# A change to a kernel

A Trainium2 kernel in raw Bass. Each change is traced through the code before it is run; then its result is given, and at the end why.

## The inputs

From the reference program:

~~~python
D_MODEL = 1024
BATCH = 1
SEQ = 512
DEPTH = 2
N_A_LAYERS = DEPTH // 2
N_B_LAYERS = DEPTH - N_A_LAYERS
EPS = 1e-6
A_HEADS = 8
A_DK = 128
A_DV = 256
A_QK_W = A_HEADS * A_DK
A_V_W = A_HEADS * A_DV
A_CONV_CH = 2 * A_QK_W + A_V_W
A_IN_W = A_CONV_CH + A_V_W + 2 * A_HEADS
CONV_W = 4
CHUNK = 64
B_Q_HEADS = 32
B_KV_HEADS = 4
B_GROUP = B_Q_HEADS // B_KV_HEADS
B_HD = 64
B_W = B_Q_HEADS * B_HD
B_KV_W = B_KV_HEADS * B_HD
WINDOW = 128
BLOCK = 128
N_BUCKETS = 32
MAX_DIST = 128
N_MIXERS = 2
POOL_WINDOWS = (2, 4, 8, 16)
N_POOL_GROUPS = len(POOL_WINDOWS)
POOL_GROUP_DIM = D_MODEL // N_POOL_GROUPS
CONV_KERNEL = 31
D_FF = ((8 * D_MODEL // 3 + 255) // 256) * 256
RMS_EPS = 1e-6
LN_EPS = 1e-5
FFN_RESIDUAL_WEIGHT = 0.5
N_POOL_LAYERS = len(range(0, DEPTH, N_MIXERS))
N_CONV_LAYERS = len(range(1, DEPTH, N_MIXERS))
_drawn_inputs = setup_inputs
def setup_inputs(seed=0):
    out = dict(first_inputs(seed))
    for name, value in second_inputs(seed + 1).items():
        if name != "x":
            out[name + "_2"] = value
    return out
def setup_inputs(seed=0):
    import zlib
    import numpy as np
    out = dict(_drawn_inputs(seed))
    spreads = {}
    factors = {'a_norm': 2.756,
     'a_o_gain': 4.891,
     'kv_norm': 8.0,
     'k_gain': 8.0,
     'b_norm': 8.0,
     'b_q_gain': 8.0,
     'b_sinks': 64.0,
     'pool_b_2': 200.0,
     'conv_b_pw1_2': 200.0,
     'conv_b_dw_2': 200.0,
     'conv_ln_b_2': 200.0,
     'conv_b_pw2_2': 200.0,
     'norm_g_2': 8.0,
     'ffn_w_in_2': 4.272,
     'ffn_w_out_2': 4.262,
     'pool_w_2': 2.956,
     'pool_scale_2': 32.184,
     'conv_w_pw1_2': 35.339,
     'conv_w_dw_2': 35.662,
     'conv_ln_g_2': 64.0,
     'conv_w_pw2_2': 26.998}
    for name, (base, spread) in spreads.items():
        noise = np.random.default_rng([zlib.crc32(name.encode()), seed]).standard_normal(out[name].shape)
        drawn = base * np.exp(spread * noise) if base else spread * noise
        out[name] = __import__('jax').numpy.asarray(drawn.astype(out[name].dtype))
    for name, factor in factors.items():
        out[name] = (out[name] * factor).astype(out[name].dtype)
    return out
~~~

## The kernel

This version passes the check below. Parts that the changes do not touch are left out, as marked.

~~~python
import math
from contextlib import ExitStack
import numpy as np
import concourse.bass as bass
from concourse import mybir
F32 = mybir.dt.float32
F32R = mybir.dt.float32r
ACT = mybir.ActivationFunctionType
ALU = mybir.AluOpType
P = 128
D = 1024
T = 512
KC = D // P
TC = T // P
A_HEADS, A_DK, A_DV, TAPS = 8, 128, 256, 4
# ... lines 16 to 19 left out
B_HEADS, B_KV, B_HD = 32, 4, 64
B_W, B_KV_W = B_HEADS * B_HD, B_KV * B_HD
WINDOW = 128
# ... lines 23 to 28 stand in the diff
PE_STEPS = 5
PE_TAPS = SHIFTS * PE_STEPS
POOL_PAD = 8
LEVELS = 5
BK = 32
TILE = 2048
# ... lines 35 to 37 left out
A_TILES = "IIII" + A_BODY * (A_PAIRS - 2) + "IIIIII" + "IIFFOO"
B_STEPS = B_HEADS // 4
B_TILES = "II" + "IIO" * (B_STEPS - 1) + "O"
FF_TILES = "II" + "IIO" * (FF_STEPS - 1) + "O"
TILES = A_TILES + "II" + B_TILES
T_KV = len(A_TILES)
T_B = T_KV + 2
T_FF = [len(TILES)]
TILES += FF_TILES
T_POOL = len(TILES)
# ... lines 48 to 54 left out
T_PW2 = len(TILES)
TILES += "O" * 4
# ... lines 57 to 62 stand in the diff
def in_before(t):
    return 2 * TILES[:t].count("I") + 8 * TILES[:t].count("F")
def out_before(t):
    return 8 * (TILES[:t].count("O") + TILES[:t].count("P"))
def pairs_before(t):
    return TILES[:t].count("O") + TILES[:t].count("F")
def at(f, t, i, period):
    return f(t) if i is None else i * (f(t + period) - f(t)) + f(t)
class Marks:
    def __init__(self, sem, names):
        self.sem, self.names = sem, names
        self.n, self.pos, self.next = len(names), {x: k for k, x in enumerate(names)}, 0
        assert len(self.pos) == self.n
    def begin(self, eng, done=0):
        if done < self.n:
            eng.sem_inc(self.sem, self.n - done)
        self.next = -done
    def done(self, name, ins):
        assert self.names[self.next % self.n] == name, (name, self.names[self.next % self.n])
        self.next += 1
        ins.then_inc(self.sem, 1)
    def wait(self, eng, name, i=0):
        eng.wait_ge(self.sem, i * self.n + (self.n + self.pos[name] + 1))
    def before(self, eng, name, i=0):
        eng.wait_ge(self.sem, i * self.n + (self.pos[name] + 1))
# ... lines 88 to 110 left out
def build(nc, x, a_norm, a_w_in, a_conv, a_A_log, a_dt_bias, a_o_gain, a_w_out, kv_norm, w_kv,
# ... lines 112 to 115 left out
    with ctx:
        def sb(name, shape, dt=F32, into=ctx):
            return into.enter_context(nc.sbuf_tensor(name, shape, dt))
# ... lines 119 to 124 stand in the diff
        w_hi = sb("w_hi", [P, 2, TILE], F32R)
        w_lo = sb("w_lo", [P, 2, TILE], F32R)
        a_hi = sb("a_hi", [P, 2, 2, T], F32R)
        a_lo = sb("a_lo", [P, 2, 2, T], F32R)
# ... lines 129 to 147 left out
        NORM_COLS = 7 * T
        B_COLS = 15688
        with ExitStack() as s:
            n_sq = sb("n_sq", [P, 2, T], into=s)
            n_sum = sb("n_sum", [P, T], into=s)
            n_rb = sb("n_rb", [P, T], into=s)
            n_rstd = sb("n_rstd", [P, T], into=s)
            n_h = sb("n_h", [P, 2, T], into=s)
# ... lines 156 to 204 left out
        with ExitStack() as s:
            sb("below_q", [P, NORM_COLS + 4 * T + 2 * T + T + TC * B_HD + P + 2 * 4 * 2 * P + 9 * 8], into=s)
# ... lines 207 to 215 stand in the diff
            sb("above_b", [P, B_COLS - 4 * T - 4 * TC * 256 - KC - P], into=s)
            band = sb("band", [P, 4, TC, P + 2 * POOL_PAD], into=s)
# ... lines 218 to 225 left out
        with ExitStack() as s:
            sb("below_out", [P, NORM_COLS], into=s)
# ... lines 228 to 233 stand in the diff
        ps = ctx.enter_context(nc.psum_tensor("ps", [P, 8, T], F32))
        raw_loaded = [sem("raw_loaded0"), sem("raw_loaded1")]
        hi_done = sem("hi_done")
        lo_done = sem("lo_done")
        chunk_done = sem("chunk_done")
        in_free = sem("in_free")
        out_free = sem("out_free")
        pair_ready = sem("pair_ready")
        a_hi_ready = sem("a_hi_ready")
# ... lines 243 to 261 left out
        SQUARES_LEFT = {POOL_STAT: (6, 7), 4: (6, 7), LAST_STAT: (7,)}
# ... lines 263 to 268 left out
        def col(name, k):
            c = PARAMS[name] + k
            return cols[:, c:c + 1]
        def cols256(w, c):
            return w[:, c].rearrange("(k p) n -> p k n", p=P)
        def rows256(w, r):
            return w[r, :].rearrange("(k p) n -> p k n", p=P)
        def load(sp, t, src, i=None, period=0):
            sp.wait_ge(lo_done, at(lambda u: u - 2 + SPLIT_CREDIT + 1, t, i, period))
            n = 1024 if len(src.shape) == 3 and src.shape[1] == 2 else 256
            dst = w_raw[:, t % 2].rearrange("p (k n) -> p k n", n=n)
            sp.dma_start(dst, src).then_inc(raw_loaded[t % 2], 16)
        def round_tile(act, t, i=None, period=0):
# ... lines 282 to 291 stand in the diff
                pe.wait_ge(h_ready, h_from + k + 1)
                for c in range(2):
                    w, dst = slice(k * 256 + c * P, k * 256 + c * P + P), ps[:, banks[c]]
# ... lines 295 to 297 left out
                    if k == KC - 1:
                        ins.then_inc(chunk_done, 1)
# ... lines 300 to 303 left out
        def products(dst, terms):
            for k, (wh, wl, xh, xl) in enumerate(terms):
                last = k == len(terms) - 1
                nc.tensor.matmul(dst, wh, xh, start=(k == 0), stop=False)
                nc.tensor.matmul(dst, wh, xl, start=False, stop=False)
# ... lines 309 to 315 stand in the diff
                bank = 2 * ((in_before(t) // 2) % 2)
                pe.wait_ge(in_free, at(in_before, t, i, period) + (IN_CREDIT if all_free else IN_CREDIT - 2))
                if h_from is not None:
                    arriving(pe, h_from, wh, wl, (bank, bank + 1), read, behind)
                    return
                for c in range(2):
                    terms = []
                    for k in range(KC):
                        w = slice(k * 256 + c * P, k * 256 + c * P + P)
                        terms.append((wh[:, w], wl[:, w], h_hi[:, k], h_lo[:, k]))
                    products(ps[:, bank + c], terms).then_inc(chunk_done, 1)
                    if c == 0 and between is not None:
# ... lines 328 to 341 stand in the diff
                src = ps[:, 4 + n % 4]
                if bias is not None:
                    ins = nc.vector.scalar_tensor_tensor(xT[:, n], src, col(bias, n), xT[:, n], ALU.add, ALU.add)
                else:
                    ins = nc.vector.scalar_tensor_tensor(xT[:, n], src, scale, xT[:, n], ALU.mult, ALU.add)
                ins.then_inc(out_free, 1)
                if stat is not None and n >= 2:
                    dve_sum(dve, stat, n - 1)
        def wait_chunk(eng, t, c, i=None, period=0):
            eng.wait_ge(chunk_done, at(chunks_before, t, i, period) + (c + 1 + CHUNK_CREDIT))
        def out_added(eng, t, n):
            eng.wait_ge(out_free, out_before(t) + n + 1 + OUT_CREDIT)
        def in_all_free(eng, t, i=None, period=0):
            eng.wait_ge(in_free, at(in_before, t, i, period) + IN_CREDIT)
        def out_all_free(eng, t, i=None, period=0):
            eng.wait_ge(out_free, at(out_before, t, i, period) + OUT_CREDIT)
        def act_squares(act, m, ready, src=None):
# ... lines 359 to 439 left out
        def dve_h(dve, m, q, gain, prev_tile=None):
# ... lines 441 to 456 left out
        def act_h(act, q, after={}):
# ... lines 458 to 462 left out
        def act_gained(act, m, q, t, gain, last=None):
# ... lines 464 to 497 left out
        ROWS = [slice(BK * n, BK * n + BK) for n in range(4)]
# ... lines 499 to 611 left out
            gates_dve.done("sp", v.tensor_tensor(g["t1"][:], g["t1"][:], g["t3"][:], ALU.add))
# ... lines 613 to 627 left out
        def gate_col(name, i, a):
            return gate[name][:, :, bass.ds(i * 2 + a, 1)]
        def pe_filler(pe, tiles, i=None, period=0, h_from=None):
# ... lines 631 to 637 stand in the diff
                        for _ in range(2 * KC):
                            yield
                        continue
                    if TILES[u] == "F":
                        pe.wait_ge(pair_ready, pairs_before(u) + 1)
                        buf = pairs_before(u) % 2
                        for n in range(8):
                            pe.wait_ge(in_free, in_before(u) + (n - 1 + IN_CREDIT))
# ... lines 646 to 965 left out
        def dve_pair(dve, t, src, i=None, period=0):
# ... lines 967 to 1069 left out
            a_dve.done("u1", v.tensor_tensor(pairs_of(binv_T, BK), mask8(LEVELS), pairs_of(binv_T, BK), ALU.subtract))
# ... lines 1071 to 1494 left out
        def dve_b(dve, j, pp):
# ... lines 1496 to 1559 left out
            else:
                add_chunks(dve, t_out, range(0, 2), i, NB)
# ... lines 1562 to 1602 stand in the diff
            round_tile(act, t + 2)
# ... lines 1604 to 1640 stand in the diff
            split_tile(dve, t + 2)
# ... lines 1642 to 1662 stand in the diff
                split_tile(dve, end + 1)
                dve_gained(dve, q, gain, lambda n: add_chunks(dve, end, (n,), scale=0.5))
            return ending
        def dve_ff_stat(dve, m):
            def ending(end):
                add_chunks(dve, end, range(0, 8), scale=0.5, stat=m)
            return ending
        pool_step, pool_biased, pool_zeroed = sem("pool_step"), sem("pool_biased"), sem("pool_zeroed")
        POOL_BANK = (0, 2, 6, 0)
        pool_consts = sem("pool_consts")
        pool_g_made, pool_g_out = sem("pool_g_made"), sem("pool_g_out")
        def gp_pool_consts(pool):
# ... lines 1675 to 1682 left out
            for g in range(4):
# ... lines 1684 to 1695 left out
                pool.wait_ge(pool_consts, n)
                step(pool.affine_select(out=band[:, g], in_=band[:, g], compare_op=ALU.is_ge, fill=0.0,
                                        base=half - POOL_PAD - 1, pattern=[[0, TC], [1, width_]],
                                        channel_multiplier=-1))
                pool.wait_ge(pool_consts, n)
                own = band[:, g, :, POOL_PAD:POOL_PAD + P]
                step(nc.gpsimd.tensor_tensor(own, own, ident[:].rearrange("p (o q) -> p o q", o=1)
                                             .to_broadcast([P, TC, P]), ALU.subtract))
            return n
# ... lines 1705 to 1711 stand in the diff
                    pe.wait_ge(pool_g_out, 1)
                for c in range(TC):
                    t = slice(c * P, c * P + P)
                    terms = []
# ... lines 1716 to 1720 left out
            def pooled(g):
                pe.wait_ge(pool_g_out, (1, 3, 3, 4)[g])
                for n in (2 * g, 2 * g + 1):
                    pe.wait_ge(out_free, out_before(T_POOL) + (n - 4 + OUT_CREDIT + 1))
# ... lines 1725 to 1731 left out
                    ins.then_inc(chunk_done, 1)
            pe.wait_ge(lo_done, T_POOL + 1 + SPLIT_CREDIT)
            in_all_free(pe, T_POOL)
            by_matrix(0)
            by_matrix(1)
# ... lines 1737 to 1743 stand in the diff
            pooled(1)
# ... lines 1745 to 1769 left out
            def add(n):
                wait_chunk(dve, T_POOL, n)
                dve.wait_ge(pool_biased, n + 1)
                v.scalar_tensor_tensor(xT[:, n], ps[:, 4 + n % 4], col("pool_scale", n), xT[:, n], ALU.mult,
                                       ALU.add).then_inc(out_free, 1)
                if n == 1:
                    split_tile(dve, T_POOL + 1)
# ... lines 1777 to 1789 left out
        glu_scratch = nc.dram_tensor("glu_scratch", [KC, P, GLU_W], F32, kind="Internal").ap()
# ... lines 1791 to 1839 left out
        ln_summed = sem("ln_summed")
# ... lines 1841 to 1847 stand in the diff
                nc.tensor.matmul(dst, wh[:, w], a_lo[:, buf, k], start=False, stop=False)
                ins = nc.tensor.matmul(dst, wl[:, w], a_hi[:, buf, k], start=False, stop=k == 1)
                if k == 1:
                    ins.then_inc(chunk_done, 1)
            pe.wait_ge(out_free, out_before(t) + OUT_CREDIT)
# ... lines 1853 to 1856 left out
            pe.wait_ge(pair_ready, pairs_before(t) + 1)
# ... lines 1858 to 1884 left out
        def act_glu(act, base, i=None):
# ... lines 1886 to 1933 left out
        def dve_glu(dve, base, i=None):
# ... lines 1935 to 2250 left out
        def gain_of(name, first=0):
            return lambda n: (name, first + n)
        block = ctx.enter_context(nc.Block())
        @block.sync
        def _(sp):
# ... lines 2256 to 2287 left out
            def ff(f):
                t, (l, k) = T_FF[f], FF_W[f]
# ... lines 2290 to 2301 stand in the diff
            ff(1)
# ... lines 2303 to 2313 left out
        def _(pool):
# ... lines 2315 to 2325 left out
                               ).then_inc(bias_loaded[pp], 16)
# ... lines 2327 to 2337 stand in the diff
            gp_sums(pool, 4)
# ... lines 2339 to 2347 left out
        def _(act):
# ... lines 2349 to 2369 left out
                    act_b(act, j, pp)
# ... lines 2371 to 2376 stand in the diff
            act_gained(act, 4, 5, T_POOL, gain_of("norm_g", 2 * KC), last=T_FF[1] + 1)
# ... lines 2378 to 2388 left out
        def _(dve):
# ... lines 2390 to 2405 left out
            with dve.Fori(0, B_KV - 1) as j:
                for pp in range(2):
# ... lines 2408 to 2421 stand in the diff
# ... lines 2422 to 2433 left out
            with pe.Fori(0, B_KV - 1) as j:
                for pp in range(2):
# ... lines 2436 to 2441 stand in the diff
# ... lines 2442 to 2451 left out
def kernel(**inputs):
# ... lines 2453 to 2458 left out
    for name in _INS:
        a = _np.ascontiguousarray(inputs[name])
        arrays[f"in_{name}_dram"] = a
        args.append(nc.dram_tensor(f"in_{name}_dram", a.shape, _mybir.dt.from_np(a.dtype), kind="ExternalInput").ap())
# ... lines 2463 to 2466 left out
~~~

## The check

Each version is built for the chip and then run in the instruction-level simulator with its race detector on. The run must end, and the outputs must be finite and agree with the reference within bounds. A version can fail by a data race, a semaphore race, a deadlock, NaN or inf, wrong values, a read of memory that it has not written, or a refusal by the build. The simulator fills memory that was never written with NaN and refuses most reads of bytes that still belong to an earlier tile. The race detector takes semaphore waits and drains, with what follows from them, as order. Queue order serves between TensorE's matmuls and transposes, except in the row-tile case below; on another engine it does not order a compute instruction's write after an earlier compute instruction's read, whatever the distance. It also counts as data races, when nothing orders them, two engines on one PSUM bank and 32-partition quadrant, reads included; two matmuls from different row tiles of one tiling mode into one bank and quadrant; and two Pool instructions in which different Q7 cores both read or both write the same 16 partitions, the cores being counted from each operand's start partition. A wait on an engine's compute instruction covers its earlier compute instructions. Most reads of SBUF or PSUM bytes last written under another tensor's name are refused, padding included.

## Change 1, to the kernel above

~~~diff
--- before.py
+++ after.py
@@ -23,6 +23,8 @@
 BUCKETS, MAX_DIST = 32, 128
 FF = 2816
 FF_STEPS = FF // 256
+HT = T // 2
+PLAIN = 2
 DW = 31
 DW_PAD = DW // 2
 SHIFTS = 4
@@ -57,6 +59,11 @@
 T_FF.append(len(TILES))
 TILES += FF_TILES
 CHUNKS = {"I": 2, "O": 8, "F": 8, "P": 8}
+def weight_slot(t):
+    f = sum(t > first + 4 for first in T_FF)
+    if f and t < T_FF[f - 1] + 2 + 3 * (FF_STEPS - 1):
+        return (T_FF[f - 1] + f - 1) % 2
+    return (t + f) % 2
 CHUNK_CREDIT, SPLIT_CREDIT, IN_CREDIT, OUT_CREDIT = 1, 2, 4, 8
 def chunks_before(t):
     return sum(CHUNKS[k] for k in TILES[:t])
@@ -119,6 +126,8 @@
         def sem(name):
             return ctx.enter_context(nc.semaphore(name))
         xT = sb("xT", [P, KC, T])
+        with ExitStack() as s:
+            mix_late = sb("mix_late", [P, 4, 4, 2, HT], F32R, into=s)
         h_hi = sb("h_hi", [P, KC, T], F32R)
         h_lo = sb("h_lo", [P, KC, T], F32R)
         w_raw = sb("w_raw", [P, 2, TILE])
@@ -207,9 +216,22 @@
             q_hi = sb("q_hi", [P, 2, 2, T], F32R, into=s)
             q_lo = sb("q_lo", [P, 2, T], F32R, into=s)
         with ExitStack() as s:
-            sb("below_c", [P, NORM_COLS], into=s)
-            f_gate = sb("f_gate", [P, 2, T], into=s)
+            sb("below_f", [P, NORM_COLS], into=s)
             f_hid = sb("f_hid", [P, 2, T], into=s)
+            mix_early = sb("mix_early", [P, 3, 4, 2, HT], F32R, into=s)
+            with ExitStack() as s2:
+                sb("below_m", [P, 4 * 2 * T], into=s2)
+                hs_b = sb("hs_b", [P, 4, T], into=s2)
+                mix_t3 = sb("mix_t3", [P, 4, HT], into=s2)
+                hs_a = sb("hs_a", [P, 4, T], into=s2)
+                mix_t2 = sb("mix_t2", [P, 4, HT], into=s2)
+            wg = sb("wg", [P, 7, 2, T], F32R, into=s)
+            wu = sb("wu", [P, 3, 2, T], F32R, into=s)
+        f_gate = n_h
+        mix_t4 = n_sq[:].rearrange("p a (b n) -> p (a b) n", n=HT)
+        mix_s1, mix_s2 = (x[:].rearrange("p (k n) -> p k n", n=P) for x in (n_sum, n_rb))
+        with ExitStack() as s:
+            sb("below_c", [P, NORM_COLS + 4 * T], into=s)
             pool_g = sb("pool_g", [P, 4, TC, 256], into=s)
             pool_bs = sb("pool_bs", [P, KC], into=s)
             pool_zero = sb("pool_zero", [P, P], F32R, into=s)
@@ -228,6 +250,7 @@
             y_tok = sb("y_tok", [P, TC, D], into=s)
         rel_scratch = nc.dram_tensor("rel_scratch", [B_HEADS, 3 * P], F32, kind="Internal").ap()
         rel_band = bass.AP(tensor=rel_scratch.tensor, offset=0, ap=[[3 * P, B_HEADS], [1, P], [1, 2 * P]])
+        band_scratch = nc.dram_tensor("band_scratch", [P, 4 * TC * (P + 2 * POOL_PAD)], F32, kind="Internal").ap()
         gate_scratch = nc.dram_tensor("gate_scratch", [2, A_HEADS, T], F32, kind="Internal").ap()
         gate_rows = [bass.AP(tensor=gate_scratch.tensor, offset=u * A_HEADS * T, ap=[[T, A_HEADS], [0, P], [1, T]])
                      for u in range(2)]
@@ -282,10 +305,10 @@
             act.wait_ge(raw_loaded[t % 2], at(lambda u: 16 * (u // 2 + 1), t, i, period))
             if t >= 2 or i is not None:
                 act.wait_ge(chunk_done, at(lambda u: chunks_before(u - 1) + CHUNK_CREDIT, t, i, period))
-            nc.scalar.activation(w_hi[:, t % 2], w_raw[:, t % 2], ACT.Copy).then_inc(hi_done, 1)
+            nc.scalar.activation(w_hi[:, weight_slot(t)], w_raw[:, t % 2], ACT.Copy).then_inc(hi_done, 1)
         def split_tile(dve, t, i=None, period=0):
             dve.wait_ge(hi_done, at(lambda u: u + 1, t, i, period))
-            nc.vector.tensor_tensor(w_lo[:, t % 2], w_raw[:, t % 2], w_hi[:, t % 2].bitcast(F32),
+            nc.vector.tensor_tensor(w_lo[:, weight_slot(t)], w_raw[:, t % 2], w_hi[:, weight_slot(t)].bitcast(F32),
                                     ALU.subtract).then_inc(lo_done, 1)
         def arriving(pe, h_from, wh, wl, banks, read=None, behind={}):
             for k in range(KC):
@@ -309,7 +332,7 @@
                 m = nc.tensor.matmul(dst, wl, xh, start=False, stop=last)
             return m
         def pe_tile(pe, t, i=None, period=0, h_from=None, all_free=False, between=None, read=None, behind={}):
-            kind, slot = TILES[t], t % 2
+            kind, slot = TILES[t], weight_slot(t)
             pe.wait_ge(lo_done, at(lambda u: u + 1 + SPLIT_CREDIT, t, i, period))
             wh, wl = w_hi[:, slot], w_lo[:, slot]
             if kind == "I":
@@ -328,14 +351,16 @@
                         between()
             else:
                 pe.wait_ge(pair_ready, at(lambda u: pairs_before(u) + 1, t, i, period))
-                buf = pairs_before(t) % 2
-                for n in range(8):
-                    pe.wait_ge(out_free, at(out_before, t, i, period) + (n - 4 + OUT_CREDIT + 1))
-                    terms = []
-                    for k in range(2):
-                        w = slice(k * D + n * P, k * D + n * P + P)
-                        terms.append((wh[:, w], wl[:, w], a_hi[:, buf, k], a_lo[:, buf, k]))
-                    products(ps[:, 4 + n % 4], terms).then_inc(chunk_done, 1)
+                pe_out(pe, t, range(8), i, period)
+        def pe_out(pe, t, ns, i=None, period=0):
+            wh, wl, buf = w_hi[:, weight_slot(t)], w_lo[:, weight_slot(t)], pairs_before(t) % 2
+            for n in ns:
+                pe.wait_ge(out_free, at(out_before, t, i, period) + (n - 4 + OUT_CREDIT + 1))
+                terms = []
+                for k in range(2):
+                    w = slice(k * D + n * P, k * D + n * P + P)
+                    terms.append((wh[:, w], wl[:, w], a_hi[:, buf, k], a_lo[:, buf, k]))
+                products(ps[:, 4 + n % 4], terms).then_inc(chunk_done, 1)
         def add_chunks(dve, t, ns, i=None, period=0, scale=1.0, bias=None, stat=None):
             for n in ns:
                 dve.wait_ge(chunk_done, at(chunks_before, t, i, period) + (n + 1 + CHUNK_CREDIT))
@@ -631,7 +656,7 @@
             def parts():
                 for u in tiles:
                     pe.wait_ge(lo_done, at(lambda w: w + 1 + SPLIT_CREDIT, u, i, period))
-                    wh, wl = w_hi[:, u % 2], w_lo[:, u % 2]
+                    wh, wl = w_hi[:, weight_slot(u)], w_lo[:, weight_slot(u)]
                     if h_from is not None and u == tiles[0]:
                         pe.wait_ge(in_free, in_before(u) + IN_CREDIT - 2)
                         arriving(pe, h_from, wh, wl, (0, 1))
@@ -1562,41 +1587,352 @@
                 split_tile(dve, t + 3, j, NB)
                 add_chunks(dve, t_out, range(2, 8), i, NB)
         f_silu, f_gated = sem("f_silu"), sem("f_gated")
+        band_stored, band_loaded = sem("band_stored"), sem("band_loaded")
+        MIX = (1, 2, 5, 6, 7, 3, 4)
+        MIX_SUMS = (5, 6, 7, 3)
+        STEPS = FF_STEPS - PLAIN
+        mix_sums, mix_hi, mix_lo = sem("mix_sums"), sem("mix_hi"), sem("mix_lo")
+        hs_made, hs_summed, hs_hi, hs_lo = sem("hs_made"), sem("hs_summed"), sem("hs_hi"), sem("hs_lo")
+        mix_pe = Marks(sem("mix_pe"), ["g1", "g2", "g5", "g6", "u1", "u2", "g7", "u6", "u5", "g3", "g4", "u7", "u3", "u4"])
+        mix_act = Marks(sem("mix_act"), ["p1g", "p5g", "u2g", "p1u", "u2u", "p5u", "s22", "s0", "s21"])
+        mix_dve = Marks(sem("mix_dve"), ["c11g", "c11u", "c22g", "c12g", "c22u", "h22", "c12u", "h0"])
+        MIX_BANK = {"g": {1: 0, 6: 0, 7: 0, 4: 0, 2: 1, 5: 3, 3: 3}, "u": {1: 2, 6: 2, 7: 2, 4: 2, 2: 1, 5: 1, 3: 1}}
+        def half_bank(b):
+            return ps[:, b, 0:HT]
+        def step_at(f, s):
+            return f * STEPS + s - PLAIN
+        def step_tile(f, s, u):
+            return T_FF[f] + 2 + 3 * (s - 1) + "guo".index(u)
+        def corner(t, r, c):
+            raw = w_raw[:, t % 2].rearrange("p (j k i n) -> p j i k n", j=2, i=2, n=P)
+            return raw[:, c, r]
+        def mix_weight(t, x):
+            return {1: lambda: corner(t, 0, 0), 2: lambda: corner(t, 0, 1), 5: lambda: mix_s1, 6: lambda: mix_s2,
+                    7: lambda: corner(t, 1, 0), 3: lambda: corner(t, 0, 1), 4: lambda: corner(t, 1, 1)}[x]()
+        def mix_slot(f, u, x):
+            q = MIX.index(x)
+            if u == "g":
+                parts = wg[:, q, 0], wg[:, q, 1]
+            elif q < 4:
+                w, c = 1 - weight_slot(T_FF[f]), slice(q * T, q * T + T)
+                parts = w_hi[:, w, c], w_lo[:, w, c]
+            else:
+                parts = wu[:, q - 4, 0], wu[:, q - 4, 1]
+            return [p.rearrange("p (k n) -> p k n", n=P) for p in parts]
+        def mix_input(x):
+            q = MIX.index(x)
+            return mix_early[:, q] if q < 3 else mix_late[:, q - 3]
+        def pe_mix(pe, f, s, u, x):
+            i, t, q = step_at(f, s), step_tile(f, s, u), MIX.index(x)
+            if q == 6:
+                pe.wait_ge(lo_done, t + 1 + SPLIT_CREDIT)
+            else:
+                pe.wait_ge(mix_lo, 6 * (2 * i + "gu".index(u)) + q + 1)
+            if s == PLAIN:
+                pe.wait_ge(hs_lo, 7 * f + q + 1)
+            name = f"{u}{x}"
+            if name == "g1":
+                in_all_free(pe, t)
+            elif x in (6, 7):
+                mix_act.wait(pe, f"{'p1' if x == 6 else 'u2'}{u}", i)
+            elif x == 3:
+                mix_act.wait(pe, f"p5{u}", i)
+            elif x == 4:
+                mix_dve.wait(pe, f"c22{u}", i)
+            elif name in ("u2", "u5"):
+                mix_dve.wait(pe, "c11g" if name == "u2" else "c11u", i)
+            wh, wl = mix_slot(f, u, x)
+            dst, src, first = half_bank(MIX_BANK[u][x]), mix_input(x), x in (1, 2, 5)
+            for k in range(4):
+                mm = lambda w, part, start, stop: nc.tensor.matmul(dst, w[:, k], src[:, k, part], start=start, stop=stop,
+                                                                   skip_group_check=not first)
+                ins = mm(wh, 0, first and k == 0, False)
+                if name == "u7" and k == 0:
+                    ins.then_inc(chunk_done, 4)
+                mm(wh, 1, False, False)
+                ins = mm(wl, 0, False, k == 3)
+            mix_pe.done(name, ins)
         def pe_ff(pe, f, m, q):
             t = T_FF[f]
             pe_tile(pe, t, h_from=8 * q, all_free=True)
             pe_sums(pe, m, t)
             pe_tile(pe, t + 1, between=lambda: pe_spread(pe, m))
-            with pe.Fori(0, FF_STEPS // 2) as i:
-                for r in range(2):
-                    for k in range(3):
-                        pe_tile(pe, t + 2 + 3 * r + k, i, 6)
+            for s in range(1, PLAIN):
+                for u in "guo":
+                    pe_tile(pe, step_tile(f, s, u))
+            for s in range(PLAIN, FF_STEPS):
+                for u, x in (("g", 1), ("g", 2), ("g", 5), ("g", 6), ("u", 1), ("u", 2), ("g", 7), ("u", 6), ("u", 5),
+                             ("g", 3), ("g", 4), ("u", 7)):
+                    pe_mix(pe, f, s, u, x)
+                to = step_tile(f, s, "o")
+                pe.wait_ge(lo_done, to + 1 + SPLIT_CREDIT)
+                pe.wait_ge(pair_ready, pairs_before(to) + 1)
+                pe_out(pe, to, range(0, 3))
+                pe_mix(pe, f, s, "u", 3)
+                pe_mix(pe, f, s, "u", 4)
+                pe_out(pe, to, range(3, 8))
             pe_tile(pe, t + 2 + 3 * (FF_STEPS - 1))
-        def f_count(f, s, c, i=None):
-            n = 2 * (FF_STEPS * f + s) + c + 1
-            return n if i is None else i * 4 + n
-        def ff_silu(act, t, c, i=None):
-            act.wait_ge(in_free, at(in_before, t, i, 6) + (c + 1 + IN_CREDIT))
+        def f_count(f, s, c):
+            return 2 * (PLAIN * f + s) + c + 1
+        def ff_silu(act, t, c):
+            act.wait_ge(in_free, in_before(t) + (c + 1 + IN_CREDIT))
             nc.scalar.activation(f_gate[:, c], f_gate[:, c], ACT.Silu).then_inc(f_silu, 1)
-        def gp_gated(pool, f, s, i=None):
+        def gp_gated(pool, f, s, c):
+            pool.wait_ge(f_silu, f_count(f, s, c))
+            nc.gpsimd.tensor_tensor(f_gate[:, c], f_gate[:, c], n_rstd[:], ALU.mult).then_inc(f_gated, 1)
+        def gp_step(pool, f, s, u):
+            tt, t, j = nc.gpsimd.tensor_tensor, step_tile(f, s, u), 2 * step_at(f, s) + "gu".index(u)
+            pool.wait_ge(raw_loaded[t % 2], 16 * (t // 2 + 1))
+            if j:
+                pool.wait_ge(mix_lo, 6 * (j - 1) + 3)
+            tt(mix_s1, corner(t, 1, 0), corner(t, 1, 1), ALU.add).then_inc(mix_sums, 1)
+            if j:
+                pool.wait_ge(mix_lo, 6 * (j - 1) + 4)
+            pool.wait_ge(mix_sums, 4 * j + 1)
+            tt(mix_s2, mix_s1, corner(t, 0, 0), ALU.subtract).then_inc(mix_sums, 1)
+            tt(corner(t, 1, 0), corner(t, 0, 0), corner(t, 1, 0), ALU.subtract).then_inc(mix_sums, 1)
+            pool.wait_ge(mix_lo, 6 * j + 2)
+            pool.wait_ge(mix_sums, 4 * j + 2)
+            tt(corner(t, 0, 1), corner(t, 0, 1), mix_s2, ALU.subtract).then_inc(mix_sums, 1)
+        def gp_ff(pool, f):
+            tt = nc.gpsimd.tensor_tensor
+            left, right = slice(0, HT), slice(HT, T)
             for c in range(2):
-                pool.wait_ge(f_silu, f_count(f, s, c, i))
-                nc.gpsimd.tensor_tensor(f_gate[:, c], f_gate[:, c], n_rstd[:], ALU.mult).then_inc(f_gated, 1)
-        def gp_ff(pool, f):
-            gp_gated(pool, f, 0)
-            with pool.Fori(0, FF_STEPS // 2) as i:
-                for r in range(2):
-                    gp_gated(pool, f, 1 + r, i)
-        def ff_round(act, f, t, i=None):
+                gp_gated(pool, f, 0, c)
+            pool.wait_ge(hs_made, 8 * f + 8)
+            tt(mix_t3[:], hs_b[:, :, right], hs_a[:, :, right], ALU.subtract).then_inc(hs_summed, 1)
+            pool.wait_ge(hs_summed, 4 * f + 1)
+            tt(hs_a[:, :, right], hs_a[:, :, right], hs_a[:, :, left], ALU.subtract).then_inc(hs_summed, 1)
+            gp_gated(pool, f, 1, 0)
+            pool.wait_ge(hs_summed, 4 * f + 2)
+            tt(mix_t2[:], hs_b[:, :, right], hs_a[:, :, right], ALU.subtract).then_inc(hs_summed, 1)
+            gp_gated(pool, f, 1, 1)
+            pool.wait_ge(hs_summed, 4 * f + 3)
+            tt(mix_t4, hs_b[:, :, left], mix_t2[:], ALU.subtract).then_inc(hs_summed, 1)
+            for s in range(PLAIN, FF_STEPS):
+                gp_step(pool, f, s, "g")
+                gp_step(pool, f, s, "u")
+        def ff_round(act, f, t):
             for c in range(2):
-                act.wait_ge(in_free, at(in_before, t, i, 6) + (c + 3 + IN_CREDIT))
-                buf = a_buf(f, t)
-                nc.scalar.activation(a_hi[:, buf, c], f_hid[:, c], ACT.Copy).then_inc(a_hi_ready, 1)
+                act.wait_ge(in_free, in_before(t) + (c + 3 + IN_CREDIT))
+                nc.scalar.activation(a_hi[:, a_buf(f, t), c], f_hid[:, c], ACT.Copy).then_inc(a_hi_ready, 1)
         def a_tile(f, t):
             s = (t - T_FF[f] + 1) // 3
             return T_FF[f] + 4 + 3 * s if s < FF_STEPS - 1 else T_FF[f] + 2 + 3 * (FF_STEPS - 1)
         def a_buf(f, t):
             return pairs_before(a_tile(f, t)) % 2
+        def act_mix(act, f, s, u, *xs):
+            i, t = step_at(f, s), step_tile(f, s, u)
+            j = 2 * i + "gu".index(u)
+            for x in xs:
+                q = MIX.index(x)
+                if q == 0:
+                    act.wait_ge(raw_loaded[t % 2], 16 * (t // 2 + 1))
+                if x in MIX_SUMS:
+                    act.wait_ge(mix_sums, 4 * j + MIX_SUMS.index(x) + 1)
+                mix_pe.before(act, f"{u}{x}", i)
+                if s == PLAIN and q >= 4:
+                    act.wait_ge(hs_lo, 7 * f + 7)
+                elif s == PLAIN and u == "u":
+                    act.wait_ge(chunk_done, chunks_before(step_tile(f, PLAIN - 1, "o")) + CHUNK_CREDIT)
+                nc.scalar.activation(mix_slot(f, u, x)[0], mix_weight(t, x), ACT.Copy).then_inc(hi_done if q == 6 else mix_hi, 1)
+        def dve_mix(dve, f, s, u, *xs):
+            t = step_tile(f, s, u)
+            j = 2 * step_at(f, s) + "gu".index(u)
+            for x in xs:
+                q = MIX.index(x)
+                if q == 6:
+                    dve.wait_ge(hi_done, t + 1)
+                else:
+                    dve.wait_ge(mix_hi, 6 * j + q + 1)
+                hi, lo = mix_slot(f, u, x)
+                nc.vector.tensor_tensor(lo, mix_weight(t, x), hi.bitcast(F32), ALU.subtract
+                                        ).then_inc(lo_done if q == 6 else mix_lo, 1)
+        HS = {1: lambda: hs_a[:, :, 0:HT], 2: lambda: hs_b[:, :, 0:HT], 5: lambda: hs_a[:, :, HT:T], 6: lambda: mix_t2[:],
+              7: lambda: mix_t3[:], 3: lambda: hs_b[:, :, HT:T], 4: lambda: mix_t4}
+        HS_SUM = {7: 1, 5: 2, 6: 3, 4: 4}
+        def act_hs(act, f, *xs):
+            for x in xs:
+                if x in HS_SUM:
+                    act.wait_ge(hs_summed, 4 * f + HS_SUM[x])
+                else:
+                    act.wait_ge(hs_made, 8 * f + 8)
+                if x == 6:
+                    act.wait_ge(chunk_done, chunks_before(step_tile(f, PLAIN - 1, "o")) + CHUNK_CREDIT)
+                nc.scalar.activation(mix_input(x)[:, :, 0], HS[x](), ACT.Copy).then_inc(hs_hi, 1)
+        def dve_hs(dve, f, *xs):
+            for x in xs:
+                dve.wait_ge(hs_hi, 7 * f + MIX.index(x) + 1)
+                into = mix_input(x)
+                nc.vector.tensor_tensor(into[:, :, 1], HS[x](), into[:, :, 0].bitcast(F32), ALU.subtract).then_inc(hs_lo, 1)
+        def mix_out_round(act, f, s):
+            t = step_tile(f, s, "o")
+            act.wait_ge(raw_loaded[t % 2], 16 * (t // 2 + 1))
+            act.wait_ge(chunk_done, chunks_before(t - 2) + CHUNK_CREDIT)
+            nc.scalar.activation(w_hi[:, weight_slot(t)], w_raw[:, t % 2], ACT.Copy).then_inc(hi_done, 1)
+        def act_step(act, f, s):
+            i, fn, m = step_at(f, s), nc.scalar.activation, mix_act.done
+            pe_done = lambda name: mix_pe.wait(act, name, i)
+            def weights(u, *xs, of=1):
+                if s + of < FF_STEPS:
+                    act_mix(act, f, s + of, u, *xs)
+            first = s == PLAIN
+            if not first:
+                mix_out_round(act, f, s)
+            pe_done("g1")
+            m("p1g", fn(f_gate[:, 0, 0:HT], half_bank(0), ACT.Copy))
+            if first:
+                weights("u", 5, 6, of=0)
+            else:
+                weights("g", 1, 2, 5)
+            pe_done("g5")
+            m("p5g", fn(f_gate[:, 1, HT:T], half_bank(3), ACT.Copy))
+            pe_done("g6")
+            m("u2g", fn(f_gate[:, 0, HT:T], half_bank(0), ACT.Copy))
+            if first:
+                weights("u", 7, of=0)
+            else:
+                weights("g", 6)
+            pe_done("u1")
+            act.wait_ge(pair_ready, pairs_before(step_tile(f, s, "o")) + 1)
+            m("p1u", fn(f_hid[:, 0, 0:HT], half_bank(2), ACT.Copy))
+            if first:
+                weights("u", 3, 4, of=0)
+                mix_out_round(act, f, s)
+            else:
+                weights("g", 7)
+            pe_done("u6")
+            m("u2u", fn(f_hid[:, 0, HT:T], half_bank(2), ACT.Copy))
+            pe_done("u5")
+            m("p5u", fn(f_hid[:, 1, HT:T], half_bank(1), ACT.Copy))
+            mix_dve.wait(act, "c22g", i)
+            m("s22", fn(f_gate[:, 1, HT:T], f_gate[:, 1, HT:T], ACT.Silu))
+            if first:
+                weights("g", 1, 2)
+            else:
+                weights("u", 1, 2, 5)
+            mix_dve.wait(act, "c12g", i)
+            m("s0", fn(f_gate[:, 0], f_gate[:, 0], ACT.Silu))
+            pe_done("g4")
+            m("s21", fn(f_gate[:, 1, 0:HT], half_bank(0), ACT.Silu))
+            if first:
+                weights("g", 5, 6, 7, 3, 4)
+                weights("u", 1, 2)
+            else:
+                weights("g", 3, 4)
+                weights("u", 6, 7)
+                weights("u", 3)
+            if s == FF_STEPS - 1:
+                round_tile(act, step_tile(f, s, "o") + 1)
+            buf = pairs_before(step_tile(f, s, "o") + (3 if s < FF_STEPS - 1 else 1)) % 2
+            mix_dve.wait(act, "h0", i)
+            fn(a_hi[:, buf, 0], f_hid[:, 0], ACT.Copy).then_inc(a_hi_ready, 1)
+            if not first:
+                weights("u", 4)
+            act.wait_ge(in_free, in_before(step_tile(f, s, "g")) + 4 + IN_CREDIT)
+            mix_dve.wait(act, "h22", i)
+            fn(a_hi[:, buf, 1], f_hid[:, 1], ACT.Copy).then_inc(a_hi_ready, 1)
+            if first:
+                weights("u", 5, 6, 7, 3, 4)
+        def dve_step(dve, f, s):
+            i, v, m = step_at(f, s), nc.vector, mix_dve.done
+            pe_done = lambda name: mix_pe.wait(dve, name, i)
+            act_done = lambda name: mix_act.wait(dve, name, i)
+            own = lambda name: mix_dve.wait(dve, name, i)
+            to = step_tile(f, s, "o")
+            gate = lambda r, c: f_gate[:, r, c * HT:c * HT + HT]
+            hid = lambda r, c: f_hid[:, r, c * HT:c * HT + HT]
+            def weights(u, *xs, of=1):
+                if s + of < FF_STEPS:
+                    dve_mix(dve, f, s + of, u, *xs)
+            def add(*ns):
+                add_chunks(dve, to, ns, scale=0.5)
+            first = s == PLAIN
+            if not first:
+                split_tile(dve, to)
+            pe_done("g2")
+            act_done("p1g")
+            m("c11g", v.tensor_tensor(gate(0, 0), half_bank(1), gate(0, 0), ALU.add))
+            if first:
+                weights("u", 5, 6, 7, of=0)
+            else:
+                weights("g", 1, 2, 5, 6)
+            pe_done("u2")
+            act_done("p1u")
+            m("c11u", v.tensor_tensor(hid(0, 0), half_bank(1), hid(0, 0), ALU.add))
+            if first:
+                weights("u", 3, 4, of=0)
+            pe_done("g7")
+            act_done("p5g")
+            m("c22g", v.tensor_tensor(gate(1, 1), half_bank(0), gate(1, 1), ALU.add))
+            if first:
+                split_tile(dve, to)
+            else:
+                weights("g", 7)
+                weights("u", 1, 2)
+            pe_done("g3")
+            act_done("u2g")
+            m("c12g", v.tensor_tensor(gate(0, 1), half_bank(3), gate(0, 1), ALU.add))
+            if first:
+                weights("g", 1, 2)
+            else:
+                weights("u", 5)
+                weights("g", 3, 4)
+            pe_done("u7")
+            act_done("p5u")
+            m("c22u", v.tensor_tensor(hid(1, 1), half_bank(2), hid(1, 1), ALU.add))
+            own("c22u")
+            act_done("s22")
+            m("h22", v.tensor_tensor(hid(1, 1), hid(1, 1), gate(1, 1), ALU.mult))
+            if first:
+                weights("g", 5, 6)
+            else:
+                weights("u", 6)
+            add(0)
+            if first:
+                weights("g", 7)
+            else:
+                weights("u", 7)
+            add(1, 2)
+            if s == FF_STEPS - 1:
+                split_tile(dve, to + 1)
+            pe_done("u3")
+            act_done("u2u")
+            m("c12u", v.tensor_tensor(hid(0, 1), half_bank(1), hid(0, 1), ALU.add))
+            own("c12u")
+            act_done("s0")
+            m("h0", v.tensor_tensor(f_hid[:, 0], f_hid[:, 0], f_gate[:, 0], ALU.mult))
+            if first:
+                weights("g", 3)
+            else:
+                weights("u", 3)
+            pe_done("u4")
+            act_done("s21")
+            v.tensor_tensor(hid(1, 0), half_bank(2), gate(1, 0), ALU.mult).then_inc(in_free, 4)
+            t_next = to + (3 if s < FF_STEPS - 1 else 1)
+            base, buf = pairs_before(t_next), pairs_before(t_next) % 2
+            def low(d):
+                dve.wait_ge(a_hi_ready, 2 * base + d + 1)
+                return v.tensor_tensor(a_lo[:, buf, d], f_hid[:, d], a_hi[:, buf, d].bitcast(F32), ALU.subtract)
+            low(0)
+            if first:
+                weights("g", 4)
+            else:
+                weights("u", 4)
+            add(3)
+            low(1).then_inc(pair_ready, 1)
+            if first:
+                weights("u", 1)
+            add(4)
+            if first:
+                weights("u", 2)
+            add(5)
+            if first:
+                weights("u", 5, 6)
+            add(6)
+            if first:
+                weights("u", 7, 3, 4)
+            add(7)
         def act_ff(act, f, m):
             t = T_FF[f]
             act_root(act, m)
@@ -1604,37 +1940,42 @@
             for c in range(2):
                 ff_silu(act, t, c)
             ff_round(act, f, t)
-            with act.Fori(0, FF_STEPS // 2) as i:
-                for r in range(2):
-                    u = t + 2 + 3 * r
-                    round_tile(act, u + 1, i, 6)
-                    ff_silu(act, u, 0, i)
-                    round_tile(act, u + 2, i, 6)
-                    ff_silu(act, u, 1, i)
-                    round_tile(act, u + 3, i, 6)
-                    ff_round(act, f, u, i)
+            u = t + 2
+            round_tile(act, u + 1)
+            ff_silu(act, u, 0)
+            if f == 0:
+                act.wait_ge(band_stored, 16)
+            act_hs(act, f, 1, 2)
+            round_tile(act, u + 2)
+            ff_silu(act, u, 1)
+            act_mix(act, f, PLAIN, "g", 1, 2)
+            act_hs(act, f, 5)
+            act_hs(act, f, 6, 7, 3, 4)
+            ff_round(act, f, u)
+            act_mix(act, f, PLAIN, "g", 5, 6, 7, 3, 4)
+            act_mix(act, f, PLAIN, "u", 1, 2)
+            for s in range(PLAIN, FF_STEPS):
+                act_step(act, f, s)
             end = t + 2 + 3 * (FF_STEPS - 1)
             if end + 1 < len(TILES):
                 round_tile(act, end + 1)
-        def ff_scale(dve, t, c, i=None):
-            wait_chunk(dve, t, c, i, 6)
+        def ff_scale(dve, t, c):
+            wait_chunk(dve, t, c)
             nc.vector.tensor_tensor(f_gate[:, c], ps[:, c], n_rstd[:], ALU.mult).then_inc(in_free, 1)
-        def ff_product(dve, f, t, s, i=None):
-            n = pairs_before(a_tile(f, t))
-            dve.wait_ge(pair_ready, n if i is None else i * 2 + n)
+        def ff_product(dve, f, t, s):
+            dve.wait_ge(pair_ready, pairs_before(a_tile(f, t)))
             for c in range(2):
-                wait_chunk(dve, t + 1, c, i, 6)
-                dve.wait_ge(f_gated, f_count(f, s, c, i))
+                wait_chunk(dve, t + 1, c)
+                dve.wait_ge(f_gated, f_count(f, s, c))
                 nc.vector.tensor_tensor(f_hid[:, c], f_gate[:, c], ps[:, 2 + c], ALU.mult).then_inc(in_free, 1)
-        def ff_pair(dve, f, t, i=None):
+        def ff_pair(dve, f, t):
             u = a_tile(f, t)
             base, buf = pairs_before(u), pairs_before(u) % 2
             for d in range(2):
-                n = 2 * base + d + 1
-                dve.wait_ge(a_hi_ready, n if i is None else i * 4 + n)
+                dve.wait_ge(a_hi_ready, 2 * base + d + 1)
                 ins = nc.vector.tensor_tensor(a_lo[:, buf, d], f_hid[:, d], a_hi[:, buf, d].bitcast(F32), ALU.subtract)
             ins.then_inc(pair_ready, 1)
-        def dve_ff(dve, f, m, ending):
+        def dve_ff(dve, f, m, gain, ending):
             t = T_FF[f]
             split_tile(dve, t + 1)
             dve_widen(dve, m)
@@ -1642,21 +1983,43 @@
             dve_copied(dve, m)
             for c in range(2):
                 ff_scale(dve, t, c)
+            if f == 0:
+                dve.wait_ge(band_stored, 16)
+            for n in range(KC):
+                into = (hs_a if n < 4 else hs_b)[:, n % 4]
+                nc.vector.scalar_tensor_tensor(into, xT[:, n], col(*gain(n)), n_rstd[:], ALU.mult, ALU.mult
+                                               ).then_inc(hs_made, 1)
             ff_product(dve, f, t, 0)
             ff_pair(dve, f, t)
-            with dve.Fori(0, FF_STEPS // 2) as i:
-                for r in range(2):
-                    u = t + 2 + 3 * r
-                    split_tile(dve, u + 1, i, 6)
-                    ff_scale(dve, u, 0, i)
-                    ff_scale(dve, u, 1, i)
-                    split_tile(dve, u + 2, i, 6)
-                    ff_product(dve, f, u, 1 + r, i)
-                    add_chunks(dve, u + 2, range(0, 2), i, 6, scale=0.5)
-                    split_tile(dve, u + 3, i, 6)
-                    add_chunks(dve, u + 2, range(2, 4), i, 6, scale=0.5)
-                    ff_pair(dve, f, u, i)
-                    add_chunks(dve, u + 2, range(4, 8), i, 6, scale=0.5)
+            u = t + 2
+            split_tile(dve, u + 1)
+            ff_scale(dve, u, 0)
+            dve_hs(dve, f, 1, 2)
+            ff_scale(dve, u, 1)
+            split_tile(dve, u + 2)
+            dve_mix(dve, f, PLAIN, "g", 1, 2)
+            dve_hs(dve, f, 5)
+            ff_product(dve, f, u, 1)
+            add = lambda *ns: add_chunks(dve, u + 2, ns, scale=0.5)
+            dve_hs(dve, f, 6)
+            add(0)
+            dve_hs(dve, f, 7)
+            add(1)
+            dve_hs(dve, f, 3)
+            add(2)
+            dve_hs(dve, f, 4)
+            add(3)
+            ff_pair(dve, f, u)
+            dve_mix(dve, f, PLAIN, "g", 5)
+            add(4)
+            dve_mix(dve, f, PLAIN, "g", 6, 7)
+            add(5)
+            dve_mix(dve, f, PLAIN, "g", 3, 4)
+            add(6)
+            dve_mix(dve, f, PLAIN, "u", 1, 2)
+            add(7)
+            for s in range(PLAIN, FF_STEPS):
+                dve_step(dve, f, s)
             ending(t + 2 + 3 * (FF_STEPS - 1))
         def dve_ff_next(dve, q, gain):
             def ending(end):
@@ -1705,7 +2068,7 @@
         POOL_CONSTS = 4 + sum((2 << g) - 1 for g in range(4)) + 4 * (TC + 2)
         def pe_pool(pe, q):
             mm = nc.tensor.matmul
-            wh, wl = w_hi[:, T_POOL % 2], w_lo[:, T_POOL % 2]
+            wh, wl = w_hi[:, weight_slot(T_POOL)], w_lo[:, weight_slot(T_POOL)]
             def by_matrix(g):
                 pe.wait_ge(h_ready, 8 * q + 2 * g + 2)
                 if g == 3:
@@ -1737,7 +2100,7 @@
             out_all_free(pe, T_POOL)
             pe_sums(pe, POOL_STAT, T_POOL, bank=4)
             by_matrix(2)
-            pe.wait_ge(pool_consts, POOL_CONSTS)
+            pe.wait_ge(band_loaded, 16)
             pe.wait_ge(pool_zeroed, 1)
             pooled(0)
             by_matrix(3)
@@ -1841,7 +2204,7 @@
         def pe_first_out(pe):
             t = T_PW2
             pe.wait_ge(lo_done, t + 1 + SPLIT_CREDIT)
-            wh, wl, buf = w_hi[:, t % 2], w_lo[:, t % 2], pairs_before(t) % 2
+            wh, wl, buf = w_hi[:, weight_slot(t)], w_lo[:, weight_slot(t)], pairs_before(t) % 2
             def half(n, k):
                 w, dst = slice(k * D + n * P, k * D + n * P + P), ps[:, 4 + n % 4]
                 nc.tensor.matmul(dst, wh[:, w], a_hi[:, buf, k], start=k == 0, stop=False)
@@ -2290,12 +2653,11 @@
                 w_in, w_out = ffn_w_in[l, k], ffn_w_out[l, k]
                 load(sp, t, cols256(w_in, slice(0, 256)))
                 load(sp, t + 1, cols256(w_in, slice(FF, FF + 256)))
-                with sp.Fori(0, FF_STEPS // 2) as i:
-                    for r in range(2):
-                        u = t + 2 + 3 * r
-                        load(sp, u, cols256(w_in, bass.ds(i * 512 + 256 * (r + 1), 256)), i, 6)
-                        load(sp, u + 1, cols256(w_in, bass.ds(i * 512 + (FF + 256 * (r + 1)), 256)), i, 6)
-                        load(sp, u + 2, rows256(w_out, bass.ds(i * 512 + 256 * r, 256)), i, 6)
+                for k in range(1, FF_STEPS):
+                    c = 256 * k
+                    load(sp, step_tile(f, k, "g"), cols256(w_in, slice(c, c + 256)))
+                    load(sp, step_tile(f, k, "u"), cols256(w_in, slice(FF + c, FF + c + 256)))
+                    load(sp, step_tile(f, k, "o"), rows256(w_out, slice(c - 256, c)))
                 load(sp, end_of(f), rows256(w_out, slice(FF - 256, FF)))
             ff(0)
             load(sp, T_POOL, pool_w[0].rearrange("g (k p) n -> p (g k) n", p=P))
@@ -2327,11 +2689,17 @@
             for pp in range(2):
                 bias_load(0, pp)
             assert gp_pool_consts(pool) == POOL_CONSTS
+            pool.wait_ge(pool_consts, POOL_CONSTS)
+            flat_band = band[:].rearrange("p g c q -> p (g c q)")
+            pool.dma_start(band_scratch, flat_band).then_inc(band_stored, 16)
             with pool.Fori(1, B_KV) as j:
                 for pp in range(2):
                     bias_load(j, pp)
             gp_sums(pool, 2)
             gp_ff(pool, 0)
+            pool.wait_ge(band_stored, 16)
+            mix_pe.wait(pool, "u4", STEPS - 1)
+            pool.dma_start(flat_band, band_scratch).then_inc(band_loaded, 16)
             pool.wait_ge(stat_ready, 3)
             nc.gpsimd.memset(pool_zero[:].bitcast(F32), 0.0).then_inc(pool_zeroed, 1)
             gp_sums(pool, POOL_STAT)
@@ -2371,6 +2739,7 @@
             for pp in range(2):
                 act_b(act, B_KV - 1, pp)
             act_gained(act, 2, 3, T_B_END - 1, gain_of("norm_g", 0), last=T_FF[0] + 1)
+            mix_act.begin(act)
             act_ff(act, 0, 2)
             act_gained(act, POOL_STAT, 4, end_of(0), gain_of("norm_g", KC), last=T_POOL + 1)
             act_pool(act, 4)
@@ -2408,14 +2777,15 @@
                     dve_b(dve, j, pp)
             for pp in range(2):
                 dve_b(dve, B_KV - 1, pp)
-            dve_ff(dve, 0, 2, dve_ff_next(dve, 4, gain_of("norm_g", KC)))
+            mix_dve.begin(dve)
+            dve_ff(dve, 0, 2, gain_of("norm_g", 0), dve_ff_next(dve, 4, gain_of("norm_g", KC)))
             dve_pool(dve, 5, gain_of("norm_g", 2 * KC))
-            dve_ff(dve, 1, 4, dve_ff_next(dve, 6, gain_of("norm_g", 3 * KC)))
-            dve_ff(dve, 2, 5, dve_ff_next(dve, 7, gain_of("norm_g", 4 * KC)))
+            dve_ff(dve, 1, 4, gain_of("norm_g", 2 * KC), dve_ff_next(dve, 6, gain_of("norm_g", 3 * KC)))
+            dve_ff(dve, 2, 5, gain_of("norm_g", 3 * KC), dve_ff_next(dve, 7, gain_of("norm_g", 4 * KC)))
             ln_dve.begin(dve)
             dve.sem_inc(taps_added, 2)
             dve_conv(dve, 7)
-            dve_ff(dve, 3, 8, dve_ff_stat(dve, 9))
+            dve_ff(dve, 3, 8, gain_of("norm_g", 5 * KC), dve_ff_stat(dve, 9))
             dve_last(dve, LAST_STAT)
         @block.tensor
         def _(pe):
@@ -2436,6 +2806,7 @@
                     pe_b(pe, j, pp)
             for pp in range(2):
                 pe_b(pe, B_KV - 1, pp)
+            mix_pe.begin(pe)
             pe_ff(pe, 0, 2, 3)
             pe_pool(pe, 4)
             pe_ff(pe, 1, 4, 5)
~~~

### Trace

1. The hunks in diff order.
 - Constants `HT`=256, `PLAIN`=2. `weight_slot` replaces `t % 2` for `w_hi`/`w_lo`.
 - `mix_late` is laid under `h_hi`/`h_lo`. New regions: `mix_early`, `hs_a`, `hs_b`, `mix_t2/3`, `wg`, `wu`. `f_gate`=`n_h`, `mix_t4`=`n_sq`, `mix_s1/s2`=`n_sum`/`n_rb`. `below_c` grows by 4T and there is a DRAM `band_scratch`.
 - `pe_out` is split out of `pe_tile`.
 - In FF steps 2..10 the "g" and "u" tiles become seven half-size products each on PSUM banks 0-3, with semaphores `mix_*`, `hs_*` and three Marks.
 - FF loops are unrolled, and `dve_ff` takes gains.
 - `band` is stored and reloaded, and PE waits `band_loaded`.
 - The `begin` calls are added.

2. Layout in words. `mix_late` is 4·4·2·256=8192, exactly `h_hi`+`h_lo`. `f_hid` is 3584-4608, `mix_early` 4608-10752, `hs_b` 14848-16896, `mix_t3` to 17920, `hs_a` to 19968, `mix_t2` to 20992. `wg` is 10752-17920 and `wu` 17920-20992. `band` begins at 3584+15688=19272, as before, since `below_c` takes over the 4T of the old gate and hidden tiles, and ends at 21576. Nothing goes above the old top.

3. Is anything read under the wrong name? `hs_a`, `mix_t2` and `wu` hit `band`. The store is issued after `pool_consts`. DVE waits `band_stored` before `hs_made`, and Pool writes `mix_t2` only after `hs_made`. The reload waits `mix_pe.wait(pool,"u4",8)` = 8·14+14+13+1 = 140, and the count after FF 0 is 14+9·14 = 140. The reload rewrites all 2304 words, and PE waits 16. When the unseen code writes `pool_bs` (9728) is not printed.

4. `wg`/`wu` with q≥4 overwrite the `hs` data: ACT waits `hs_lo` 7f+7, after every read of it. `mix_late` overwrites `h`: x=6 waits `chunk_done` through plain tile T_FF+3, the last reader. The next stage writes `h` only after chunks of the end tile, which follow u4 on PE.

5. Weight slots, f=0, T=T_FF. Plain tiles T..T+4 alternate. Tiles T+5..T+31 return T%2, and T+32 returns the other. u products 1,2,5,6 use the other slot in four 512-word pieces, after `chunk_done` covers T+3. `mix_out_round` waits chunks before `t - 2`, so the previous "o" has finished. `round_tile(end)` needs chunks through the last "u", signalled by `then_inc(chunk_done, 4)` on the first u7 matmul. The Trainium skill's TensorE page says matmuls complete in program order, so u6 and u5 have finished reading the slot.

6. PSUM. g1 starts bank 0; `p1g` reads it before g6, `u2g` before g7, `c22g` before g4. Bank 3: g5, `p5g`, g3, `c12g`. Bank 1: g2, `c11g`, u2, `c11u`, u5, `p5u`, u3, `c12u`. Bank 2: u1, `p1u`, u6, `u2u`, u7, `c22u`, u4. Each following PE write waits the named reader, and the next step's g1 waits `in_free`, whose +4 comes after all DVE reads and after `s21`. The skill's PSUM page makes bank × quadrant the unit. The half-bank starts are x=1,2,5 only, and later products add where the bits are set.

7. Do the products form the right sums? Pool makes S1=A21+A22, S2=S1−A11, S3=A11−A21, S4=A12−S2. The inputs are t3=B22−B12, then t1=B12−B11, t2=B22−t1, t4=B21−t2. C11=P1+P2, C22=P1+P6+P7+P5, C12=P1+P6+P5+P3, C21=P1+P6+P7+P4 with t4's sign reversed. The code gives these. The `hs` inputs carry gain and `n_rstd`, so the later second multiply by `n_rstd` is rightly gone. Gains 0, 2KC, 3KC, 5KC fit the norm order.

8. Marks order. PE issues g1 g2 g5 g6 u1 u2 g7 u6 u5 g3 g4 u7 u3 u4, as listed. ACT and DVE call `done` in their listed orders too.

9. Is `mix_lo` counted in order? In non-first steps DVE makes g q0-4, then u1,u2,u5, then g3. PE's g3 waits 6 (relative), which u1 alone can meet. However, PE passes u6 earlier, waiting 6+3+1=10; the tenth increment is u6's, after g3's ninth. So g3's low part is complete. On DVE g3 waits `mix_hi` 6, but u5 before it waited 9, which is g3's high part. u1 waits 7, u2 waits 8: each only later than needed.

10. Does that later wait close a cycle? DVE u5 (after `c12g`) needs ACT's g3, after `s21`, after PE g4, which needs `c22g` and older weights. ACT `s0` needs `c12g`, already issued. g3 needs only Pool's four g sums. Pool's S4 for u waits relative 8, DVE u5, whose sum S1 is already made. No cycle. DVE u2 needs ACT u5, which follows `s22` and `c22g`, issued earlier.

11. Pool hazards. S1(j+1) overwrites `mix_s1` after `mix_lo` 6j+3: for u that is relative 9, past u5. `mix_s2` waits 10, past u6. Pool's own reads are covered by `mix_sums` 4j+1 and 4j+2. The overwrite of corner (0,1) waits relative 8, past x=2's low part.

12. Raw slots. `lo_done` rises in order g4, u4, o. For step 2 "u" 4 precedes `split_tile(to)`. The load of tile t waits t−2, and x=4 is the last reader of its tile.

13. `f_hid`/`f_gate` reuse. `p1u` waits `pair_ready` of this step's "o". ACT passed `h0`, `h22` and the `in_free` +4 before the next `p1g`. The `a_hi` buffer was last read by "o" of step s−1, covered by `mix_out_round`. `pe_out` 0-2 need only adds 4-6 of the previous "o"; u3 then releases `c12u`, after adds 0-2 on DVE. That order moves.

14. `hs` reads of `xT` precede the first add. The add follows `f_gated` for step 1, and Pool gives that after waiting `hs_made` 8f+8, so the write after read is ordered.

15. Last trip, s=10. `weights` does nothing for s+1=11. ACT rounds the end tile and DVE splits it after add 2, the pair buffer being that of `to + 1`. `n_sum` is reused by the statistics after `mix_hi` and `mix_lo` covered its readers, and `n_sq` after `hs_hi` and `hs_lo` covered its readers.

16. No fault is found in the printed lines. The riskiest access is PE's g3 read of a low part whose own wait is too low; the u6 wait of 10 before it closes that. What remains is left-out code that may keep data in columns now taken by FF, so the forecast is a pass with some doubt.

Verdict before the run: it passes the check (chance of passing: 77 in 100).

### Result

The version passed the check.

## Why change 1 passed

A near version deadlocked:

~~~text
DeadlockException: Deadlock detected!
simulate(): machine quiescent with 52 timeline(s) still parked — deadlock:
  core 0 I-17293: parked on SemWait { wait: SyncWait { sync_type: semaphore, id: 171, ant_name: Some("mix_act"), wait_mode: sem_ge_imm, wait_value: Some(19), wait_reg: None }, receive_overhead_ns: 29 }
  core 0 I-17311
~~~

From that version to this one:

~~~diff
--- before.py
+++ after.py
@@ -1828,11 +1828,11 @@
             mix_dve.wait(act, "h0", i)
             fn(a_hi[:, buf, 0], f_hid[:, 0], ACT.Copy).then_inc(a_hi_ready, 1)
-            if first:
-                weights("u", 5, 6, 7, 3, 4)
-            else:
+            if not first:
                 weights("u", 4)
             act.wait_ge(in_free, in_before(step_tile(f, s, "g")) + 4 + IN_CREDIT)
             mix_dve.wait(act, "h22", i)
             fn(a_hi[:, buf, 1], f_hid[:, 1], ACT.Copy).then_inc(a_hi_ready, 1)
+            if first:
+                weights("u", 5, 6, 7, 3, 4)
         def dve_step(dve, f, s):
             i, v, m = step_at(f, s), nc.vector, mix_dve.done
~~~

The change holds because ACT, at the end of `first` steps, issues the high part of `a_hi[:, buf, 1]` before `weights("u", 5, 6, 7, 3, 4)`.

Take f=0, s=2, where the next "u" has j=3. ACT's u3 waits `mix_sums` 4·3+3+1=16, Pool's S4. Pool issues S4 only after `mix_lo` 6·3+2=20, which is DVE's u2. In `dve_step`, `weights("u", 2)` stands after `low(1)`, and by then `mix_lo` is only 18. `low(1)` waits for the second `a_hi_ready` increment. In the near version that increment came after ACT's u3, so ACT, Pool and DVE wait in a ring. Here it comes first, and the ring opens.

The message shows `mix_act` parked at 19 = 1·9+9+0+1, that is `p1g` of i=1, which ACT reaches only in the next step. The parked instruction is likely PE's g6 (`mix_act.wait` of `p1g`); the message names no engine. DVE's own `p1g` wait lies behind `low(1)`.

The deciding rule comes from the code's own in-order waits. In later steps ACT issues u3 before the `a_hi` writes, but there DVE makes u1, u2 and u5 right after `c22g` and `c12g`, so S4 is not held back.

On a chip. No chip run of this version is shown, and a pass in the simulator leaves that open.

The trace in hindsight. The forecast was right, but the place most prone to break was not traced. Step 10 comes closest: it follows Pool's u S4 and ends "No cycle", yet its counts (relative 8 met by DVE u5) are those of non-first steps. In the `first` branch the same wait is met by u2, after `low(1)`, and the order against `a_hi` was never examined. Recounted, 140 in step 3, the waits 6, 9 and 10 in step 9, and the columns in step 2 agree. Step 9's closing of the g3 wait is sound. Step 3 left the unprinted `pool_bs` write open, and step 16 kept a doubt about left-out code; the pass settles both for the simulator only.

To carry over. When one engine's queue mixes preparation of the next step's weights with the handover of this step's result, trace every branch of the peeled first step for a ring through the helper engine's sums.
